# A change to a kernel

A Trainium2 kernel in Tile for eight cores. Each change is traced through the code before it is run; then its result is given, and at the end why.

## The inputs

From the reference program:

~~~python
D_MODEL = 1024
BATCH = 1
SEQ = 512
DEPTH = 2
CHUNK = 64
EPS = 1e-6
NEG_INF = -1e30
N_NORMS = 6
D_FF = 2816
FFN_RES = 0.5
ROPE_THETA = 10000.0
C_CONV = D_MODEL // 2
CONV_K = 31
H_DIFF = 4
HD_DIFF = 64
DV_DIFF = 2 * HD_DIFF
W_DIFF = H_DIFF * 2 * HD_DIFF
Q_BLOCK = 128
H_CH = 8
HD_CH = 64
W_CH = H_CH * HD_CH
PAST_CHUNKS = 8
BAND = (PAST_CHUNKS + 1) * CHUNK
REL_PAST_MAX = 256
REL_FUT_MAX = CHUNK - 1
N_REL = REL_PAST_MAX + REL_FUT_MAX + 1
N_BRANCH = 3
OFF_GLU = 0
OFF_DQ = OFF_GLU + 2 * C_CONV
OFF_DK = OFF_DQ + W_DIFF
OFF_DV = OFF_DK + W_DIFF
OFF_CQ = OFF_DV + W_DIFF
OFF_CK = OFF_CQ + W_CH
OFF_CV = OFF_CK + W_CH
OFF_GATE = OFF_CV + W_CH
D_IN = OFF_GATE + N_BRANCH * D_MODEL
kernel_name = "hybrid_gated_conv_diffattn_chunkattn_macaron"
_drawn_inputs = setup_float32
def setup_float32(seed: int = 0) -> dict:
    key = jax.random.key(0)
    ks = jax.random.split(key, 24)
    f32 = jnp.float32
    def w(k, shape, fan_in):
        return jax.random.normal(k, shape, f32) * fan_in ** -0.5
    x = jax.random.normal(ks[0], (BATCH, SEQ, D_MODEL), f32)
    norm_g = 1.0 + 0.05 * jax.random.normal(ks[1], (DEPTH, N_NORMS, D_MODEL), f32)
    ffn1_in = w(ks[2], (DEPTH, D_MODEL, 2 * D_FF), D_MODEL)
    ffn1_out = w(ks[3], (DEPTH, D_FF, D_MODEL), D_FF)
    w_in = w(ks[4], (DEPTH, D_MODEL, D_IN), D_MODEL)
    gate_b = 0.1 * jax.random.normal(ks[5], (DEPTH, N_BRANCH * D_MODEL), f32)
    conv_dw = w(ks[6], (DEPTH, CONV_K, C_CONV), CONV_K)
    conv_b = 0.02 * jax.random.normal(ks[7], (DEPTH, C_CONV), f32)
    conv_ln = jnp.stack([1.0 + 0.05 * jax.random.normal(ks[8], (DEPTH, C_CONV), f32),
                         0.02 * jax.random.normal(ks[9], (DEPTH, C_CONV), f32)], axis=1)
    w_conv_out = w(ks[10], (DEPTH, C_CONV, D_MODEL), C_CONV)
    diff_lambda = 0.1 * jax.random.normal(ks[11], (DEPTH, 4, HD_DIFF), f32)
    w_diff_out = w(ks[12], (DEPTH, W_DIFF, D_MODEL), W_DIFF)
    rel_bias = 0.2 * jax.random.normal(ks[13], (DEPTH, H_CH, N_REL), f32)
    w_chunk_out = w(ks[14], (DEPTH, W_CH, D_MODEL), W_CH)
    w_o = w(ks[15], (DEPTH, D_MODEL, D_MODEL), D_MODEL)
    ffn2_in = w(ks[16], (DEPTH, D_MODEL, 2 * D_FF), D_MODEL)
    ffn2_out = w(ks[17], (DEPTH, D_FF, D_MODEL), D_FF)
    return {"x": x, "norm_g": norm_g, "ffn1_in": ffn1_in, "ffn1_out": ffn1_out,
            "w_in": w_in, "gate_b": gate_b, "conv_dw": conv_dw, "conv_b": conv_b,
            "conv_ln": conv_ln, "w_conv_out": w_conv_out, "diff_lambda": diff_lambda,
            "w_diff_out": w_diff_out, "rel_bias": rel_bias, "w_chunk_out": w_chunk_out,
            "w_o": w_o, "ffn2_in": ffn2_in, "ffn2_out": ffn2_out}
def setup_float32(seed=0):
    import zlib
    import numpy as np
    out = dict(_drawn_inputs(seed))
    spreads = {}
    factors = {}
    for name, (base, spread) in spreads.items():
        noise = np.random.default_rng([zlib.crc32(name.encode()), seed]).standard_normal(out[name].shape)
        drawn = base * np.exp(spread * noise) if base else spread * noise
        out[name] = __import__('jax').numpy.asarray(drawn.astype(out[name].dtype))
    for name, factor in factors.items():
        out[name] = (out[name] * factor).astype(out[name].dtype)
    return out
def setup_inputs():
    return {k: jnp.asarray(v).astype(jnp.bfloat16) for k, v in setup_float32(0).items()}
~~~

## The kernel

This version passes the check below.

~~~python
import math
import numpy as np
import concourse.bass as bass
import concourse.tile as tile
from concourse import mybir
BF = mybir.dt.bfloat16
F32 = mybir.dt.float32
I32 = mybir.dt.int32
A = mybir.AluOpType
AF = mybir.ActivationFunctionType
AX = mybir.AxisListType
NCORE = 8
GROUPS = [list(range(NCORE))]
D = 1024
S = 512
NK = D // 128
DEPTH = 2
FF = 2816
FFC = FF // NCORE
FT = (128, 128, 96)
MB = 2
MT = S // MB
NS = 4
ST = S // NS
OT = ST // NCORE
EPS = 1e-6
NEG = -1e30
CONV_K = 31
NPAIR = 16
RK1, RK2, RF, RMAGIC = -3.14853568, 4.45648406, 0.43328845, 1597063007.0
ALL = ("core_a", "core_b", "hbm")
OFF_DQ, OFF_DK, OFF_DV = 1024, 1536, 2048
OFF_CQ, OFF_CK, OFF_CV, OFF_G = 2560, 3072, 3584, 4096
def input_shard_spec():
    return {
        "ffn1_out": (None, ALL, None),
        "ffn2_out": (None, ALL, None),
        "conv_dw": (None, None, ALL),
        "conv_b": (None, ALL),
        "w_conv_out": (None, None, ALL),
        "w_diff_out": (None, None, ALL),
        "w_chunk_out": (None, None, ALL),
        "rel_bias": (None, ALL, None),
        "w_o": (None, ALL, None),
    }
def _rope_tables():
    inv = (10000.0 ** (-np.arange(0, 64, 2, dtype=np.float32) / 64)).astype(np.float32)
    ang = np.arange(S, dtype=np.float32)[:, None] * inv[None, :]
    cos, sin = np.cos(ang).T, np.sin(ang).T
    return np.tile(cos, (4, 1)).astype(np.float32), np.tile(sin, (4, 1)).astype(np.float32)
def _rot_matrix():
    r = np.zeros((128, 128), np.float32)
    for b in (0, 64):
        for i in range(32):
            r[b + 32 + i, b + i] = -1.0
            r[b + i, b + 32 + i] = 1.0
    return r
def _diff_masks():
    m = np.zeros((2, 128, MT), np.float32)
    for u in range(2):
        q = (u * 128 + np.arange(128)) // 64
        k = np.arange(MT) // 64
        m[u][k[None, :] > q[:, None]] = NEG
    return m
def kernel(tc: tile.TileContext, ins: dict, outs: list) -> None:
    nc = tc.nc
    out = outs[0]
    eye = np.eye(128, dtype=np.float32)
    consts = np.concatenate([eye, eye[::-1], _rot_matrix()], axis=1)
    sel2 = np.concatenate([np.eye(64), np.eye(64)], axis=0)
    blk = np.kron(np.eye(2), np.ones((64, 64)))
    import ml_dtypes
    bfnp = ml_dtypes.bfloat16
    epsr = np.zeros((128, 2, 128), np.float32)
    for j, e in enumerate((D * EPS, 4 * D * EPS)):
        hi = np.float32(np.float32(e).astype(bfnp))
        epsr[0, j], epsr[1, j] = hi, e - hi
    consts = np.concatenate([consts, np.ones((128, 128)), blk / 512.0, sel2, epsr.reshape(128, 256)],
                            axis=1).astype(np.float32)
    c_dram = nc.inline_tensor(consts.astype(bfnp), name="c_mats")
    cosv, sinv = _rope_tables()
    cos_dram = nc.inline_tensor(cosv, name="c_cos")
    sin_dram = nc.inline_tensor(sinv, name="c_sin")
    msk_dram = nc.inline_tensor(_diff_masks().astype(bfnp), name="c_msk")
    ext_dram = [nc.dram_tensor(f"relext{l}", [1, 640], BF) for l in range(DEPTH)]
    from contextlib import ExitStack
    with ExitStack() as es:
        es.enter_context(nc.allow_non_contiguous_dma("strided parameter slices"))
        es.enter_context(nc.allow_low_precision("bf16 matmul operands"))
        cst = es.enter_context(tc.sbuf_pool(name="cst", bufs=1))
        wp = es.enter_context(tc.sbuf_pool(name="wp", bufs=1))
        sb = es.enter_context(tc.sbuf_pool(name="sb", bufs=2))
        ps = es.enter_context(tc.psum_pool(name="ps", bufs=8))
        def pt(shape=(128, 512), dt=F32, name="p"):
            return ps.tile(list(shape), dt, name=name, tag="p")
        xin = []
        for m in range(MB):
            t = sb.tile([128, 2, D], BF, name=f"xin{m}", tag=f"OG{m}", bufs=1)
            xin += [t[:, 0, :], t[:, 1, :]]
        cm = cst.tile([128, 7 * 128 + 64], BF, name="cm")
        par1 = cst.tile([104, 128], BF, name="par1")
        par2 = cst.tile([64, 128], BF, name="par2")
        xown = cst.tile([64, D], BF, name="xown")
        def load_x(i, eng=None):
            (eng or nc.scalar).dma_start(out=xin[i], in_=ins["x"][0, i * 128:(i + 1) * 128, :])
        load_x(0, nc.sync)
        load_x(1, nc.scalar)
        nc.sync.dma_start(out=par1[0:96, :], in_=ins["norm_g"][:, :, :].rearrange("l n (k c) -> (l n k) c", c=128))
        nc.scalar.dma_start(out=cm[:], in_=c_dram[:, :])
        pid = nc.sync.partition_id()
        gpid = nc.gpsimd.partition_id()
        apid = nc.scalar.partition_id()
        I = cm[:, 0:128]
        J = cm[:, 128:256]
        ROT = cm[:, 256:384]
        ONES = cm[:, 384:512]
        BLK = cm[:, 512:640]
        SEL2 = cm[:, 640:704]
        EPSR = [cm[0:2, 704:832], cm[0:2, 832:960]]
        wgu, wout, wmix, wa, wb, wc, wo = {}, {}, {}, {}, {}, {}, {}
        def load_now(pieces):
            for _, f, _ in pieces:
                f(nc.sync, pid)
        def load_ffn(l, which):
            w = wp.tile([128, NK, 2, FFC], BF, name=f"wgu{l}{which}", tag=f"wgu{which}")
            o = wp.tile([128, 3, D], BF, name=f"wout{l}{which}", tag=f"wout{which}")
            wgu[l, which], wout[l, which] = w, o
            src = ins[f"ffn{which}_in"][l].rearrange("(k p) c -> p k c", p=128)
            osrc = ins[f"ffn{which}_out"][l]
            res = []
            for gu in range(2):
                for kh in range(2):
                    res.append((1.1, lambda eng, p, gu=gu, kh=kh: eng.dma_start(
                        out=w[:, kh * 4:kh * 4 + 4, gu, :], in_=src[:, kh * 4:kh * 4 + 4, bass.ds(p * FFC + gu * FF, FFC)]), w[0:1, kh * 4, gu, 0:1]))
            res.append((1.6, lambda eng, p: eng.dma_start(out=o[:, 0:2, :], in_=osrc[0:256, :].rearrange("(k p) c -> p k c", p=128)), o[0:1, 0, 0:1]))
            res.append((0.6, lambda eng, p: eng.dma_start(out=o[0:96, 2, :], in_=osrc[256:352, :]), o[0:1, 2, 0:1]))
            return res
        MIXC = 1088
        def load_mix(l):
            w = wp.tile([128, NK, MIXC], BF, name=f"wmix{l}", tag="wmix")
            src = ins["w_in"][l].rearrange("(k p) c -> p k c", p=128)
            pieces = [
                (0, lambda p: p * 64, 64), (64, lambda p: p * 64 + 512, 64),
                (128, lambda p: (p // 2) * 128 + OFF_DQ, 128), (256, lambda p: (p // 2) * 128 + OFF_DK, 128),
                (384, lambda p: p * 64 + OFF_CQ, 64), (448, lambda p: p * 64 + OFF_CK, 64),
                (512, lambda p: (p // 2) * 128 + OFF_DV, 128), (640, lambda p: p * 64 + OFF_CV, 64),
                (704, lambda p: p * 128 + OFF_G, 128), (832, lambda p: p * 128 + OFF_G + 1024, 128),
                (960, lambda p: p * 128 + OFF_G + 2048, 128),
            ]
            wmix[l] = w
            a = wp.tile([128, NCORE, 128], BF, name=f"wa{l}", tag="wa")
            c = wp.tile([128, NCORE, 128], BF, name=f"wc{l}", tag="wc")
            b = wp.tile([128, 4, 128], BF, name=f"wb{l}", tag="wb")
            o = wp.tile([128, D], BF, name=f"wo{l}", tag="wo")
            wa[l], wb[l], wc[l], wo[l] = a, b, c, o
            res = []
            for (of, st, n) in pieces:
                res.append((n * 0.0115, lambda eng, p, of=of, st=st, n=n: eng.dma_start(out=w[:, :, of:of + n], in_=src[:, :, bass.ds(st(p), n)]), w[0:1, 0, of:of + 1]))
            res.append((0.7, lambda eng, p: eng.dma_start(out=b[:], in_=ins["w_diff_out"][l].rearrange("(h p) c -> p h c", p=128)), b[0:1, 0, 0:1]))
            for h in range(2):
                res.append((0.7, lambda eng, p, h=h: eng.dma_start(out=a[h * 64:h * 64 + 64], in_=ins["w_conv_out"][l].rearrange("(s p) c -> p s c", p=64)), a[h * 64:h * 64 + 1, 0, 0:1]))
                res.append((0.7, lambda eng, p, h=h: eng.dma_start(out=c[h * 64:h * 64 + 64], in_=ins["w_chunk_out"][l].rearrange("(s p) c -> p s c", p=64)), c[h * 64:h * 64 + 1, 0, 0:1]))
            res.append((0.8, lambda eng, p: eng.dma_start(out=o[:], in_=ins["w_o"][l]), o[0:1, 0:1]))
            return res
        wq = []
        def pump(us, after=None):
            while wq and us > 0:
                t, f, first_el = wq[0][1].pop(0)
                if after is not None:
                    nc.vector.tensor_copy(first_el, gate_src(after))
                f(nc.sync, pid)
                us -= t
                if not wq[0][1]:
                    wq.pop(0)
        def gate_src(t):
            ap = t[0:1]
            while len(ap.shape) > 2:
                ap = ap[:, 0]
            return ap[:, 0:1]
        def flush(key):
            while any(k == key for k, _ in wq):
                pump(0.1)
        cosk = cst.tile([128, S], F32, name="cosk")
        sink = cst.tile([128, S], F32, name="sink")
        maskd = cst.tile([128, MT], BF, name="maskd")
        lamv = cst.tile([128, DEPTH, 4, 64], BF, name="lamv")
        rb = cst.tile([1, DEPTH, 320], BF, name="rb")
        nc.gpsimd.memset(par2[32:64, :], 0.0)
        nc.gpsimd.dma_start(out=rb[:], in_=ins["rel_bias"][:, :, :].rearrange("l o r -> o l r"))
        xrows = ins["x"][0].rearrange("(j r t) d -> j r t d", r=NCORE, t=OT)
        for j in range(NS):
            nc.gpsimd.dma_start(out=xown[j * OT:(j + 1) * OT, :], in_=xrows[j, bass.ds(gpid, 1)].squeeze(0))
        for l in range(DEPTH):
            nc.scalar.dma_start(out=par1[96 + 3 * l:99 + 3 * l, :],
                                in_=ins["gate_b"][l, :].rearrange("(g c) -> g c", g=3)[:, bass.ds(apid * 128, 128)])
        for h in range(2):
            nc.gpsimd.dma_start(out=par1[102:104, h * 64:h * 64 + 64], in_=ins["conv_b"][:, :])
            nc.gpsimd.dma_start(out=par2[0:32, h * 64:h * 64 + 64],
                                in_=ins["conv_ln"][:, :, :].rearrange("l t (s c) -> (l t s) c", c=64))
        for l in range(DEPTH):
            nc.gpsimd.dma_start(out=par2[32 + 16 * l:48 + 16 * l, 0:64], in_=ins["conv_dw"][l, 0:31:2, :])
            nc.gpsimd.dma_start(out=par2[32 + 16 * l:47 + 16 * l, 64:128], in_=ins["conv_dw"][l, 1:31:2, :])
        Bt = [cst.tile([128, 512], BF, name=f"Bt{l}") for l in range(DEPTH)]
        for l in range(DEPTH):
            ext = cst.tile([1, 640], BF, name=f"ext{l}")
            nc.gpsimd.tensor_copy(ext[:, 0:256], rb[:, l, 319:320].to_broadcast([1, 256]))
            nc.gpsimd.tensor_copy(ext[:, 255:575], rb[:, l, ::-1])
            nc.gpsimd.tensor_copy(ext[:, 575:640], rb[:, l, 0:1].to_broadcast([1, 65]))
            nc.gpsimd.dma_start(out=ext_dram[l][:, :], in_=ext[:])
        for l in range(DEPTH):
            base = ext_dram[l][0:1, 0:512]
            nc.gpsimd.dma_start(out=Bt[l][:], in_=bass.AP(tensor=base.tensor, offset=base.offset, ap=[[1, 128], [1, 512]]))
            nc.gpsimd.memset(Bt[l][64:128, 448:512], NEG)
        first = load_ffn(0, 1)
        load_now(first[:4])
        load_x(2, nc.sync)
        load_x(3, nc.sync)
        load_now(first[4:])
        nc.sync.dma_start(out=cosk[:], in_=cos_dram[:, :])
        nc.sync.dma_start(out=sink[:], in_=sin_dram[:, :])
        nc.sync.dma_start(out=maskd[:], in_=msk_dram[bass.ds(pid % 2, 1), :, :].squeeze(0))
        nc.sync.dma_start(out=lamv[:].rearrange("p l a d -> p (l a d)"),
                            in_=ins["diff_lambda"][:, :, :].rearrange("l a d -> (l a d)").partition_broadcast(128))
        first = load_mix(0)
        load_now(first[:4])
        wq.append(((0, "mix"), first[4:]))
        wq.append(((0, 2), load_ffn(0, 2)))
        clock = [0.0]
        def mm(o, lhsT, rhs, start, stop, share=1, **kw):
            n = 1
            for d in rhs.shape[1:]:
                n *= d
            clock[0] += max(n, 40) / 1950.0 / share
            nc.tensor.matmul(o, lhsT, rhs, start=start, stop=stop, **kw)
        def tp(o, i_, ident):
            clock[0] += 0.066
            nc.tensor.transpose(o, i_, ident)
        def now(lat=0.0):
            return clock[0] + lat
        def run(threads):
            live = [[0.0, -1, i, g] for i, g in enumerate(threads)]
            def at(e):
                return e[0]() if callable(e[0]) else e[0]
            while live:
                times = [(at(e), e) for e in live]
                ready = [e for t, e in times if t <= clock[0] + 1e-9]
                if not ready:
                    clock[0] = min(t for t, _ in times)
                    assert clock[0] < 1e8
                    continue
                e = min(ready, key=lambda e: (e[1], e[2]))
                try:
                    e[0], e[1] = next(e[3])
                except StopIteration:
                    live.remove(e)
        def rsqrt(v, shape, name, bufs=2):
            y = sb.tile(shape, F32, name=f"{name}y", tag=f"{name}y", bufs=bufs)
            a = sb.tile(shape, F32, name=f"{name}a", tag=f"{name}a", bufs=bufs)
            nc.vector.tensor_scalar(y[:].bitcast(I32), v.bitcast(I32), -0.5, RMAGIC, op0=A.mult, op1=A.add)
            nc.vector.tensor_tensor(a[:], y[:], y[:], op=A.mult)
            nc.vector.tensor_tensor(a[:], a[:], v, op=A.mult)
            nc.vector.scalar_tensor_tensor(a[:], a[:], RK1, a[:], op0=A.add, op1=A.mult)
            nc.vector.scalar_tensor_tensor(y[:], a[:], RK2, y[:], op0=A.add, op1=A.mult)
            return y
        hT = [None] * MB
        hc = [None] * MB
        xres = [None] * NS
        ssx = [None] * NS
        g0T = [None] * NS
        gcol = cst.tile([128, DEPTH, 6, NK], F32, name="gcol")
        def prologue(j):
            G = sb.tile([128, NK, ST], BF, name=f"g0T{j}", tag=f"g0T{j}", bufs=1)
            xi = xin[j]
            hx = sb.tile([128, D], BF, name=f"hx{j}", tag=f"rs{j}", bufs=1)
            ss = sb.tile([128, 1], F32, name="ssx", tag="ssx")
            sq = sb.tile([128, D], BF, name="sqx", tag=("hc0", "hc1", "rs0", "rs1")[j], bufs=1)
            if j % 2 == 0:
                nc.scalar.activation(sq[:], xi, AF.Square, accum_out=ss[:])
            else:
                nc.vector.scalar_tensor_tensor(sq[:], xi, 1.0, xi, op0=A.mult, op1=A.mult, accum_out=ss[:])
            v = sb.tile([128, 1], F32, name="vx", tag="vx")
            nc.vector.tensor_scalar(v[:], ss[:], D * EPS, None, op0=A.add)
            r = rsqrt(v[:], [128, 1], "rx")
            nc.vector.tensor_scalar(hx[:], xi, r[:], None, op0=A.mult)
            yield now(0.0), 0
            for kq in range(2):
                p = pt([128, 4, ST], BF, name="ps_p")
                for k in range(4):
                    kk = kq * 4 + k
                    tp(p[:, k, :], hx[:, kk * 128:(kk + 1) * 128], I)
                nc.vector.tensor_tensor(G[:, kq * 4:kq * 4 + 4, :], p[:],
                                        gcol[:, 0, 0, kq * 4:kq * 4 + 4].unsqueeze(2).to_broadcast([128, 4, ST]), op=A.mult)
            g0T[j] = G
        gb05 = cst.tile([128, DEPTH, 3], F32, name="gb05")
        cbias = cst.tile([128, DEPTH], F32, name="cbias")
        lnp = cst.tile([128, DEPTH, 2, NCORE], F32, name="lnp")
        dwt = cst.tile([128, DEPTH, NPAIR], BF, name="dwt")
        nlam = cst.tile([128, DEPTH], F32, name="nlam")
        Dg = [cst.tile([128, NPAIR, 64], BF, name=f"Dg{l}") for l in range(DEPTH)]
        def params_a():
            pp1 = pt([128, 1024], BF, name="ps_pp1")
            tp(pp1[:, 0:96], par1[0:96, :], I[0:96, 0:96])
            gsrc = pp1[:, 0:96].rearrange("p (l n k) -> p l n k", l=DEPTH, n=6)
            for n, f in ((0, 32.0), (1, 16.0), (2, 32.0), (3, 32.0), (4, 32.0), (5, 16.0)):
                nc.vector.tensor_scalar(gcol[:, :, n, :], gsrc[:, :, n, :], f * RF, None, op0=A.mult)
        def params_b():
            pxo = pt([128, NK, NS * OT], BF, name="ps_pxo")
            for k in range(NK):
                tp(pxo[:, k, :], xown[:, k * 128:(k + 1) * 128], I[0:64, 0:64])
            sq = sb.tile([128, NK, NS * OT], BF, name="sqxo", tag="sqxo", bufs=1)
            nc.scalar.activation(sq[:], pxo[:], AF.Square)
            for j in range(NS):
                xres[j] = sb.tile([128, NK, OT], F32, name=f"xres{j}", tag=f"xres{j}")
                nc.vector.tensor_copy(xres[j][:], pxo[:, :, j * OT:(j + 1) * OT])
            ssx0 = cst.tile([128, NS, OT], F32, name="ssx0")
            p = pt(name="ps_x")
            sumsq_mm(p[:, 0:NS * OT], sq, 0)
            nc.vector.tensor_copy(ssx0[:].rearrange("p j t -> p (j t)"), p[:, 0:NS * OT])
            for j in range(NS):
                ssx[j] = ssx0[:, j]
        def params_c():
            pp2 = pt([128, 1024], BF, name="ps_pp2")
            tp(pp2[:, 0:104], par1[:, :], I[0:104, 0:104])
            tp(pp2[:, 104:168], par2[:, :], I[0:64, 0:64])
            nc.vector.tensor_scalar(gb05[:], pp2[:, 96:102].rearrange("p (l g) -> p l g", l=DEPTH), 0.5, None, op0=A.mult)
            nc.vector.tensor_copy(cbias[:], pp2[:, 102:104])
            lsrc = pp2[:, 104:136].rearrange("p (l t s) -> p l t s", l=DEPTH, t=2)
            for t, f in ((0, 0.5 * RF), (1, 0.5)):
                nc.vector.tensor_scalar(lnp[:, :, t], lsrc[:, :, t], f, None, op0=A.mult)
            nc.vector.tensor_scalar(dwt[:], pp2[:, 136:168].rearrange("p (l t) -> p l t", l=DEPTH), 0.5, None, op0=A.mult)
            for l in range(DEPTH):
                nc.gpsimd.tensor_tensor(Dg[l][:], SEL2.unsqueeze(1).to_broadcast([128, NPAIR, 64]),
                                        dwt[:, l, :].unsqueeze(2).to_broadcast([128, NPAIR, 64]), op=A.mult)
            lpr = cst.tile([128, DEPTH, 2, 64], F32, name="lpr")
            lsum = cst.tile([128, DEPTH, 2], F32, name="lsum")
            lexp = cst.tile([128, DEPTH, 2], F32, name="lexp")
            nc.vector.tensor_tensor(lpr[:], lamv[:, :, 0::2, :], lamv[:, :, 1::2, :], op=A.mult)
            nc.vector.tensor_reduce(lsum[:], lpr[:], axis=AX.X, op=A.add)
            nc.scalar.activation(lexp[:], lsum[:], AF.Exp)
            for l in range(DEPTH):
                li = 0.8 - 0.6 * math.exp(-0.3 * l)
                nc.vector.scalar_tensor_tensor(nlam[:, l:l + 1], lexp[:, l, 1:2], -li, lexp[:, l, 0:1], op0=A.add, op1=A.subtract)
        Z, KD, CK, VB = {}, {}, {}, {}
        for l in range(DEPTH):
            Z[l] = cst.tile([128, S + 32], BF, name=f"Z{l}")
            KD[l] = cst.tile([128, S], BF, name=f"KD{l}")
            CK[l] = cst.tile([64, S], BF, name=f"CK{l}")
            VB[l] = cst.tile([128, 4, 192], BF, name=f"VB{l}")
        def hk(m, k):
            return hT[m][:, :, k, :]
        def hks(j, l, which, k):
            if l == 0 and which == 1:
                return g0T[j][:, k, :]
            s = j % 2
            return hT[j // 2][:, s * NCORE:(s + 1) * NCORE, k, :]
        def send_partials(j, P):
            R = sb.tile([128, NCORE, NK, OT], BF, name=f"rs{j}", tag=f"rs{j}", bufs=1)
            with tc.collective(replica_groups=GROUPS, shared_outs=[R[:]], sems=1, stream=f"s{j}") as cc:
                inc = cc.remote_dma_broadcast_einops(R[:], P[:], remote_sem=cc.sems[0], rearrange="R p S k t -> S p R k t")
                cc.wait_inc(cc.sems[0], inc, acquire=[R[:]])
            return R
        def sumsq_mm(o, sq, eps=None):
            n = o.shape[1]
            if eps is not None:
                mm(o, EPSR[eps], ONES[0:2, 0:n], start=True, stop=False)
            for k in range(NK):
                mm(o, ONES, sq[:, k], start=(eps is None and k == 0), stop=(k == NK - 1))
        def bc(col):
            return col.unsqueeze(2).to_broadcast([128, NK, OT])
        def post(j, P, gpost, gpre):
            m, s = j // 2, j % 2
            R = send_partials(j, P)
            x = xres[j]
            last = gpre is None
            if not last:
                xgp = sb.tile([128, NK, OT], F32, name=f"xgp{j}", tag=f"xgp{j}", bufs=1)
                nc.gpsimd.tensor_tensor(xgp[:], x[:], bc(gpre), op=A.mult)
            yield now(2.6), 0
            Y = pt(name=f"ps_Y{j}")
            for r_ in range(NCORE):
                mm(Y[:, 0:NK * OT], I, R[:, r_].rearrange("p k t -> p (k t)"), start=(r_ == 0), stop=(r_ == NCORE - 1))
            Yv = Y[:, 0:NK * OT].rearrange("p (k t) -> p k t", t=OT)
            sq = sb.tile([128, NK, OT], BF, name=f"sq{j}", tag=f"sq{j}", bufs=1)
            nc.scalar.activation(sq[:], Yv, AF.Square)
            yg = sb.tile([128, NK, OT], F32, name=f"yg{j}", tag=f"yg{j}", bufs=1)
            nc.vector.tensor_tensor(yg[:], Yv, bc(gpost), op=A.mult)
            pump(1.0, yg)
            if not last:
                cross = sb.tile([128, NK, 2, OT], BF, name=f"cr{j}", tag=f"cr{j}", bufs=1)
                nc.vector.tensor_tensor(cross[:, :, 0, :], x[:], yg[:], op=A.mult)
                nc.scalar.activation(cross[:, :, 1, :], yg[:], AF.Square)
                ygg = sb.tile([128, NK, OT], F32, name=f"ygg{j}", tag=f"ygg{j}", bufs=1)
                nc.gpsimd.tensor_tensor(ygg[:], yg[:], bc(gpre), op=A.mult)
            yield now(0.5), 0
            ps1 = pt(name=f"ps_n{j}")
            sumsq_mm(ps1[:, 0:OT], sq, 1)
            r = rsqrt(ps1[:, 0:OT], [128, OT], f"r{j}")
            rb_ = r[:].unsqueeze(1).to_broadcast([128, NK, OT])
            if last:
                nc.vector.tensor_tensor(yg[:], yg[:], rb_, op=A.mult)
                nc.vector.tensor_tensor(xfin[m][:, :, s, :], x[:], yg[:], op=A.add)
                return
            yield now(0.3), 0
            pq = pt(name=f"ps_q{j}")
            sumsq_mm(pq[:, 0:2 * OT], cross)
            nc.gpsimd.tensor_tensor(ygg[:], ygg[:], rb_, op=A.mult)
            nc.gpsimd.tensor_tensor(xgp[:], xgp[:], ygg[:], op=A.add)
            st = sb.tile([128, 3, OT], F32, name=f"st{j}", tag=f"st{j}")
            nc.vector.tensor_tensor(st[:, 0], pq[:, OT:2 * OT], r[:], op=A.mult)
            nc.vector.scalar_tensor_tensor(st[:, 1], pq[:, 0:OT], 2.0, r[:], op0=A.mult, op1=A.mult)
            nc.vector.tensor_tensor(st[:, 0], st[:, 0], r[:], op=A.mult)
            nc.vector.tensor_tensor(st[:, 1], st[:, 1], ssx[j], op=A.add)
            nc.vector.tensor_tensor(st[:, 2], st[:, 0], st[:, 1], op=A.add)
            ssx[j] = st[:, 2]
            r2 = rsqrt(st[:, 2], [128, OT], f"r{j}")
            yield now(2.7), 0
            h = sb.tile([128, NK, OT], BF, name=f"h{j}", tag=f"h{j}")
            nc.vector.tensor_tensor(h[:], xgp[:], r2[:].unsqueeze(1).to_broadcast([128, NK, OT]), op=A.mult)
            if s == 0:
                hT[m] = sb.tile([128, 2 * NCORE, NK, OT], BF, name=f"hT{m}", tag=f"hT{m}", bufs=1)
            G = hT[m][:, s * NCORE:(s + 1) * NCORE]
            with tc.collective(replica_groups=GROUPS, shared_outs=[G], sems=1, stream=f"s{j}") as cc:
                inc = cc.remote_dma_broadcast_einops(G, h[:], remote_sem=cc.sems[0], repeat="R p k t -> S p R k t")
                cc.wait_inc(cc.sems[0], inc, acquire=[G])
            xn = sb.tile([128, NK, OT], F32, name=f"xres{j}", tag=f"xres{j}")
            nc.gpsimd.tensor_tensor(yg[:], yg[:], rb_, op=A.mult)
            nc.gpsimd.tensor_tensor(xn[:], x[:], yg[:], op=A.add)
            xres[j] = xn
            yield now(2.6), 1
        def evac_partials(p, P, jq):
            nc.scalar.activation(P[:, :, 4 * jq:4 * jq + 4, :].rearrange("p s j t -> p j s t"),
                                 p[:].rearrange("p (j s t) -> p j s t", j=4, t=OT), AF.Copy)
        def ffn(j, l, which):
            w, wo_ = wgu[l, which], wout[l, which]
            hid = sb.tile([128, 3, ST], BF, name=f"hid{j}", tag=f"hid{j}", bufs=1)
            def proj_in(o, gu, i):
                n = FT[i]
                for k in range(NK):
                    mm(o, w[:, k, gu, i * 128:i * 128 + n], hks(j, l, which, k), start=(k == 0), stop=(k == NK - 1))
            def glu(n, a, b, pg, pu_):
                t = sb.tile([128, 2 * ST], BF, name="ft", tag="ft")
                s_ = sb.tile([128, 2 * ST], F32, name="fs", tag="fs")
                nn = (b - a) * ST
                nc.scalar.activation(t[0:n, 0:nn], pg, AF.Tanh, scale=0.5)
                nc.vector.scalar_tensor_tensor(s_[0:n, 0:nn], t[0:n, 0:nn], 1.0, pg, op0=A.add, op1=A.mult)
                if pu_ is not None:
                    nc.vector.tensor_tensor(hid[0:n, a:b, :].rearrange("p i t -> p (i t)"), s_[0:n, 0:nn], pu_, op=A.mult)
                return s_
            p2 = pt(name=f"ps_fa{j}")
            proj_in(p2[0:96, 0:ST], 0, 2)
            proj_in(p2[0:96, ST:2 * ST], 1, 2)
            glu(96, 2, 3, p2[0:96, 0:ST], p2[0:96, ST:2 * ST])
            yield now(), 1
            pg = pt(name=f"ps_fg{j}")
            for i in range(2):
                proj_in(pg[:, i * ST:(i + 1) * ST], 0, i)
            s_ = glu(128, 0, 2, pg[:, 0:2 * ST], None)
            if l == 0 and which == 1:
                pump(2.5, s_)
            yield now(), 1
            pu = pt(name=f"ps_fu{j}")
            for i in range(2):
                proj_in(pu[:, i * ST:(i + 1) * ST], 1, i)
            nc.vector.tensor_tensor(hid[:, 0:2, :].rearrange("p i t -> p (i t)"), s_[:, 0:2 * ST], pu[:, 0:2 * ST], op=A.mult)
            yield now(0.6), 1
            P = sb.tile([128, NCORE, NK, OT], BF, name=f"P{j}", tag=f"P{j}", bufs=1)
            for jq in range(2):
                p = pt(name=f"ps_fo{j}")
                for q in range(4):
                    jj = 4 * jq + q
                    for i in (2, 0, 1):
                        n = FT[i]
                        mm(p[:, q * ST:(q + 1) * ST], wo_[0:n, i, jj * 128:(jj + 1) * 128], hid[0:n, i, :],
                           start=(i == 2), stop=(i == 1))
                evac_partials(p, P, jq)
                if jq == 0:
                    yield now(), 1
            return P
        def proj(m, l, o, n):
            p = pt(name=f"ps_proj{m}_{o}")
            for k in range(NK):
                mm(p[0:n, 0:MT], wmix[l][:, k, o:o + n], hk(m, k), start=(k == 0), stop=(k == NK - 1))
            return p
        def softmax(sp, nk, name):
            nm = sb.tile([128, 1], F32, name=f"{name}nm", tag=f"{name}nm")
            nc.vector.tensor_reduce(nm[:], sp[:, 0:nk], axis=AX.X, op=A.max, negate=True)
            e = sb.tile([128, 512], BF, name=f"{name}e", tag=f"{name}e")
            sm = sb.tile([128, 1], F32, name=f"{name}s", tag=f"{name}s")
            nc.scalar.activation(e[:, 0:nk], sp[:, 0:nk], AF.Exp, bias=nm[:], accum_out=sm[:])
            return e, sm
        def transposed(a, nk, da, eng, b_=None, db=None):
            p = pt([128, 4, 128], name="ps_tr")
            nb = nk // 128
            for b in range(nb):
                mm(p[:, b, :], a[:, b * 128:(b + 1) * 128], da, start=True, stop=b_ is None)
                if b_ is not None:
                    mm(p[:, b, :], b_[:, b * 128:(b + 1) * 128], db, start=False, stop=True)
            t = sb.tile([128, 4, 128], BF, name="aT", tag="aT", bufs=3)
            if eng == 0:
                nc.vector.tensor_copy(t[:, 0:nb], p[:, 0:nb])
            else:
                nc.scalar.activation(t[:, 0:nb], p[:, 0:nb], AF.Copy)
            return t
        def mixer(m, l):
            t0 = m * MT
            li = 0.8 - 0.6 * math.exp(-0.3 * l)
            cfac = 1.0 - li
            T = sb.tile([128, 3, MT], BF, name="T", tag="T")
            hcm = sb.tile([128, NK, MT], BF, name=f"hc{m}", tag=f"hc{m}", bufs=1)
            def gate(g):
                p = proj(m, l, 704 + g * 128, 128)
                nc.scalar.activation(T[:, g, :], p[:, 0:MT], AF.Tanh, scale=0.5, bias=gb05[:, l, g:g + 1])
            p = proj(m, l, 0, 128)
            tg = sb.tile([64, MT], BF, name="tg", tag="tg")
            nc.scalar.activation(tg[:], p[64:128, 0:MT], AF.Tanh, scale=0.5)
            nc.vector.scalar_tensor_tensor(Z[l][0:64, 30 + t0:30 + t0 + MT], tg[:], 1.0, p[0:64, 0:MT], op0=A.add, op1=A.mult)
            nc.vector.tensor_copy(Z[l][64:128, 29 + t0:29 + t0 + MT], Z[l][0:64, 30 + t0:30 + t0 + MT])
            z_rdy = now(1.4)
            pump(1.0, Z[l][64:128, 29 + t0:29 + t0 + MT])
            yield now(), 1
            for s_ in range(2):
                nc.gpsimd.tensor_copy(hcm[:, :, s_ * ST:(s_ + 1) * ST].rearrange("p k (r t) -> p r k t", t=OT),
                                      hT[m][:, s_ * NCORE:(s_ + 1) * NCORE])
            pqk = pt([128, 2, MT], name=f"ps_qk{m}")
            for j, o in enumerate((128, 256)):
                for k in range(NK):
                    mm(pqk[:, j, :], wmix[l][:, k, o:o + 128], hk(m, k), start=(k == 0), stop=(k == NK - 1))
            qc = sb.tile([128, 2, MT], BF, name="qc", tag="qc")
            qs = sb.tile([128, 2, MT], BF, name="qs", tag="qs")
            nc.vector.tensor_tensor(qc[:], pqk[:], cosk[:, t0:t0 + MT].unsqueeze(1).to_broadcast([128, 2, MT]), op=A.mult)
            nc.vector.tensor_tensor(qs[:], pqk[:], sink[:, t0:t0 + MT].unsqueeze(1).to_broadcast([128, 2, MT]), op=A.mult)
            rope_t = now(1.5)
            yield max(now(), z_rdy), 1
            cv = pt(name=f"ps_cv{m}")
            for t in range(NPAIR):
                for h in range(2):
                    st = t0 + h * 128 + 2 * t
                    mm(cv[h * 64:h * 64 + 64, 0:128], Dg[l][:, t, :], Z[l][:, st:st + 128],
                       start=(t == 0), stop=(t == NPAIR - 1), share=2)
            zp = sb.tile([128, NCORE, 16], BF, name="zp", tag="zp")
            nc.scalar.activation(zp[:].rearrange("p s t -> p (s t)"), cv[:, 0:128], AF.Identity, bias=cbias[:, l:l + 1])
            ZR = sb.tile([128, NCORE, 16], BF, name=f"ZR{m}", tag=f"ZR{m}", bufs=1)
            with tc.collective(replica_groups=GROUPS, shared_outs=[ZR[:]], sems=1, stream=f"z{m}") as cc:
                inc = cc.remote_dma_broadcast_einops(ZR[:], zp[:], remote_sem=cc.sems[0], rearrange="R p S t -> S p R t")
                cc.wait_inc(cc.sems[0], inc, acquire=[ZR[:]])
            z_t = now()
            pc = proj(m, l, 384, 128)
            CQ = sb.tile([64, MT], BF, name="CQ", tag="CQ")
            nc.scalar.activation(CQ[:], pc[0:64, 0:MT], AF.Copy, scale=0.125)
            nc.scalar.activation(CK[l][:, t0:t0 + MT], pc[64:128, 0:MT], AF.Copy)
            yield max(now(), rope_t), 1
            pr = pt([128, 2, MT], name=f"ps_pr{m}")
            for j in range(2):
                mm(pr[:, j, :], I, qc[:, j, :], start=True, stop=False)
                mm(pr[:, j, :], ROT, qs[:, j, :], start=False, stop=True)
            Q = sb.tile([128, 128], BF, name="Q", tag="Q")
            nc.scalar.activation(Q[:], pr[:, 0, bass.ds((apid % 2) * 128, 128)], AF.Copy, scale=0.125)
            nc.scalar.activation(KD[l][:, t0:t0 + MT], pr[:, 1, :], AF.Copy)
            rot_t = now(0.8)
            yield now(), 1
            cs = []
            for qt in range(2):
                g = 2 * m + qt
                nk = 128 * (g + 1)
                s_ = pt(name=f"ps_s{m}")
                mm(s_[:, 0:nk], J, Bt[l][:, (3 - g) * 128:512], start=True, stop=False)
                mm(s_[:, 0:nk], CQ[:, qt * 128:(qt + 1) * 128], CK[l][:, 0:nk], start=False, stop=True)
                e, sm = softmax(s_, nk, f"c{qt}")
                r = sb.tile([128, 1], F32, name=f"c{qt}r", tag=f"c{qt}r")
                nc.vector.reciprocal(r[:], sm[:])
                dg = sb.tile([128, 128], BF, name=f"dg{qt}", tag=f"dg{qt}")
                nc.vector.tensor_scalar(dg[:], I, r[:], None, op0=A.mult)
                cs.append((e, dg))
            cs_t = now(2.2)
            yield max(now(), rot_t), 0
            pay = sb.tile([128, 2, 128], BF, name="pay", tag="pay")
            nk = MT * (m + 1)
            sp = [pt(name=f"ps_d0{m}"), pt(name=f"ps_d1{m}")]
            for c in range(2):
                mm(sp[c][:, 0:nk], Q[c * 64:c * 64 + 64, :], KD[l][c * 64:c * 64 + 64, 0:nk], start=True, stop=False, share=2)
            for c in range(2):
                mm(sp[c][:, t0:t0 + MT], I, maskd[:], start=False, stop=True)
            e0, s0 = softmax(sp[0], nk, "d0")
            e1, s1 = softmax(sp[1], nk, "d1")
            r1 = sb.tile([128, 1], F32, name="d1r", tag="d1r")
            nc.vector.reciprocal(r1[:], s1[:])
            nc.vector.scalar_tensor_tensor(r1[:], r1[:], s0[:], nlam[:, l:l + 1], op0=A.mult, op1=A.mult)
            dd = sb.tile([128, 128], BF, name="dd", tag="dd")
            nc.vector.tensor_scalar(dd[:], I, r1[:], None, op0=A.mult)
            s0sq = sb.tile([128, 1], F32, name="s0sq", tag="s0sq")
            nc.vector.scalar_tensor_tensor(s0sq[:], s0[:], EPS / (cfac * RF) ** 2, s0[:], op0=A.mult, op1=A.mult)
            ds_t = now(2.8)
            yield now(), 1
            pv = pt(name=f"ps_pv{m}")
            for tt in range(2):
                for k in range(NK):
                    mm(pv[:, tt * 192:(tt + 1) * 192], hcm[:, k, tt * 128:(tt + 1) * 128], wmix[l][:, k, 512:704],
                       start=(k == 0), stop=(k == NK - 1))
            nc.scalar.activation(VB[l][:, 2 * m:2 * m + 2, :].rearrange("p a c -> p (a c)"), pv[:, 0:384], AF.Copy)
            yield now(), 1
            gate(0)
            yield max(now(), z_t + 3.2), 0
            zsq = sb.tile([128, NCORE, 16], BF, name="zsq", tag="zsqs")
            nc.scalar.activation(zsq[:], ZR[:], AF.Square)
            pst = pt([128, 2, 16], name=f"ps_st{m}")
            for s in range(NCORE):
                mm(pst[:, 0, :], BLK, ZR[:, s, :], start=(s == 0), stop=(s == NCORE - 1))
            yield now(0.2), 0
            for s in range(NCORE):
                mm(pst[:, 1, :], BLK, zsq[:, s, :], start=(s == 0), stop=(s == NCORE - 1))
            zm = sb.tile([128, 16], F32, name="zm", tag="zm")
            var = sb.tile([128, 16], F32, name="var", tag="var")
            nc.vector.tensor_copy(zm[:], pst[:, 0, :])
            nc.vector.tensor_tensor(var[:], zm[:], zm[:], op=A.mult)
            nc.vector.tensor_tensor(var[:], pst[:, 1, :], var[:], op=A.subtract)
            nc.vector.tensor_scalar(var[:], var[:], 0.0, EPS, op0=A.max, op1=A.add)
            zr = rsqrt(var[:], [128, 16], "zr")
            zc = sb.tile([128, NCORE, 16], F32, name="zcs", tag="zcs")
            nc.vector.tensor_tensor(zc[:], ZR[:], zm[:].unsqueeze(1).to_broadcast([128, NCORE, 16]), op=A.subtract)
            nc.vector.tensor_tensor(zc[:], zc[:], zr[:].unsqueeze(1).to_broadcast([128, NCORE, 16]), op=A.mult)
            nc.vector.tensor_tensor(zc[:], zc[:], lnp[:, l, 0, :].unsqueeze(2).to_broadcast([128, NCORE, 16]), op=A.mult)
            nc.vector.tensor_tensor(zc[:], zc[:], lnp[:, l, 1, :].unsqueeze(2).to_broadcast([128, NCORE, 16]), op=A.add)
            zt = sb.tile([128, NCORE, 16], F32, name="zts", tag="zts")
            nc.scalar.activation(zt[:], zc[:], AF.Tanh)
            zs = sb.tile([128, NCORE, 16], BF, name="zss", tag="zss")
            nc.vector.scalar_tensor_tensor(zs[:], zt[:], 1.0, zc[:], op0=A.add, op1=A.mult)
            ZS = sb.tile([128, NCORE, NCORE, 16], BF, name=f"ZS{m}", tag=f"ZG{m}", bufs=1)
            with tc.collective(replica_groups=GROUPS, shared_outs=[ZS[:]], sems=1, stream=f"z{m}") as cc:
                inc = cc.remote_dma_broadcast_einops(ZS[:], zs[:], remote_sem=cc.sems[0], repeat="R p s t -> S p R s t")
                cc.wait_inc(cc.sems[0], inc, acquire=[ZS[:]])
            zs_t = now(4.0 + 3.4)
            yield max(now(), cs_t), 0
            aTs = [transposed(cs[qt][0], 128 * (2 * m + qt + 1), cs[qt][1], 1) for qt in range(2)]
            yield max(now(), ds_t), 0
            aT = transposed(e0, nk, I, 1, e1, dd)
            poc_t = now(0.5)
            yield now(), 1
            gate(1)
            yield max(now(), poc_t), 0
            poc = pt(name=f"ps_oc{m}")
            for b in range(2 * m + 2):
                for qt in range(2):
                    g = 2 * m + qt
                    if b <= g:
                        mm(poc[qt * 64:qt * 64 + 64, 0:128], VB[l][:, b, 128:192], aTs[qt][:, b, :],
                           start=(b == 0), stop=(b == g), share=2)
            nc.vector.tensor_copy(pay[:, 1, :], poc[:, 0:128])
            po = pt(name=f"ps_po{m}")
            for b in range(nk // 128):
                mm(po[:, 0:128], aT[:, b, :], VB[l][:, b, 0:128], start=(b == 0), stop=(b == nk // 128 - 1))
            osq = sb.tile([128, 128], BF, name="osq", tag="osq")
            oss = sb.tile([128, 1], F32, name="oss", tag="oss")
            nc.scalar.activation(osq[:], po[:, 0:128], AF.Square, accum_out=oss[:])
            ov = sb.tile([128, 1], F32, name="ov", tag="ov")
            nc.vector.scalar_tensor_tensor(ov[:], oss[:], 1.0 / (128 * (cfac * RF) ** 2), s0sq[:], op0=A.mult, op1=A.add)
            orr = rsqrt(ov[:], [128, 1], "od")
            on = sb.tile([128, 128], BF, name="on", tag="on")
            nc.vector.tensor_scalar(on[:], po[:, 0:128], orr[:], None, op0=A.mult)
            po_t = now(2.2)
            yield now(), 1
            gate(2)
            yield max(now(), po_t), 0
            pot = pt([128, 1024], BF, name=f"ps_ot{m}")
            tp(pot[:, 0:128], on[:], I)
            nc.scalar.activation(pay[:, 0, :], pot[:, 0:128], AF.Copy)
            OG = sb.tile([128, NCORE, 2, 128], BF, name=f"OG{m}", tag=f"OG{m}", bufs=1)
            with tc.collective(replica_groups=GROUPS, shared_outs=[OG[:]], sems=1, stream=f"s{m}") as cc:
                inc = cc.remote_dma_broadcast_einops(OG[:], pay[:], remote_sem=cc.sems[0], repeat="R p b t -> S p R b t")
                cc.wait_inc(cc.sems[0], inc, acquire=[OG[:]])
            og_t = now(3.4)
            yield max(now(), zs_t), 0
            mx = sb.tile([128, MT], F32, name="mx", tag="mx", bufs=1)
            mb_ = sb.tile([128, MT], F32, name="mb_", tag="mb_", bufs=1)
            mc = sb.tile([128, MT], F32, name="mc", tag="mc", bufs=1)
            mix = sb.tile([128, MT], BF, name="mix", tag="mix")
            def half_proj(w, src):
                ph = [pt(name="ps_h0"), pt(name="ps_h1")]
                for s in range(NCORE):
                    for h in range(2):
                        mm(ph[h][:, 0:128], w[h * 64:h * 64 + 64, s, :], src(h, s), start=(s == 0), stop=(s == NCORE - 1), share=2)
                return ph
            def gated(o, g, ph):
                for h in range(2):
                    nc.vector.scalar_tensor_tensor(o[:, h * 128:(h + 1) * 128], T[:, g, h * 128:(h + 1) * 128], 1.0, ph[h][:, 0:128],
                                                   op0=A.add, op1=A.mult)
            gated(mx, 0, half_proj(wa[l], lambda h, s: ZS[h * 64:h * 64 + 64, :, s, :]))
            yield max(now(), og_t), 0
            pb = pt(name=f"ps_pb{m}")
            for h in range(4):
                mm(pb[:, 0:MT], wb[l][:, h, :], OG[:, 2 * h:2 * h + 2, 0, :], start=(h == 0), stop=(h == 3))
            nc.vector.scalar_tensor_tensor(mb_[:], T[:, 1, :], 1.0, pb[:, 0:MT], op0=A.add, op1=A.mult)
            nc.vector.tensor_tensor(mb_[:], mx[:], mb_[:], op=A.add)
            gated(mc, 2, half_proj(wc[l], lambda h, s: OG[h * 64:h * 64 + 64, s, 1, :]))
            nc.vector.tensor_tensor(mix[:], mc[:], mb_[:], op=A.add)
            yield now(1.3), 0
            for s_ in range(2):
                P = sb.tile([128, NCORE, NK, OT], BF, name=f"P{2 * m + s_}", tag=f"P{2 * m + s_}", bufs=1)
                for jq in range(2):
                    p = pt(name=f"ps_wo{m}")
                    for q in range(4):
                        jj = 4 * jq + q
                        mm(p[:, q * ST:(q + 1) * ST], wo[l][:, jj * 128:(jj + 1) * 128], mix[:, s_ * ST:(s_ + 1) * ST],
                           start=True, stop=True)
                    evac_partials(p, P, jq)
                mixP[m, l, s_] = P
        mixP = {}
        nready = {}
        xfin = [sb.tile([128, NK, 2, OT], BF, name=f"xf{m}", tag=f"xf{m}", bufs=1) for m in range(MB)]
        def finish(m):
            p = pt([128, 2, 128], BF, name="ps_p")
            for k in range(NK):
                q, k2 = k // 2, k % 2
                mm(p[q * 32:q * 32 + 32, k2, :], xfin[m][:, k].rearrange("p s t -> p (s t)"), I, start=True, stop=True, is_transpose=True)
            f = sb.tile([128, 256], BF, name="fo", tag="fo")
            nc.vector.tensor_copy(f[:], p[:].rearrange("p a b -> p (a b)"))
            FG = sb.tile([128, NCORE, 256], BF, name=f"FG{m}", tag=f"OG{m}", bufs=1)
            with tc.collective(replica_groups=GROUPS, shared_outs=[FG[:]], sems=1, stream=f"s{2 * m}") as cc:
                inc = cc.remote_dma_broadcast_einops(FG[:], f[:], remote_sem=cc.sems[0], repeat="R p c -> S p R c")
                cc.wait_inc(cc.sems[0], inc, acquire=[FG[:]])
            ov = out[0, m * MT:(m + 1) * MT, :].rearrange("(s r t) d -> s t r d", s=2, t=OT)
            for q in range(4):
                for s_ in range(2):
                    eng = nc.sync if s_ == 0 else nc.scalar
                    eng.dma_start(out=ov[s_, :, :, q * 256:(q + 1) * 256], in_=FG[q * 32 + s_ * OT:q * 32 + (s_ + 1) * OT])
        finished = {}
        def stage_done(l, what):
            finished[l, what] = finished.get((l, what), 0) + 1
            if finished[l, what] == (MB if what == "mix" else NS) and l + 1 < DEPTH:
                if what == "mix":
                    wq.append(((l + 1, what), load_mix(l + 1)))
                else:
                    wq.append(((l + 1, what), load_ffn(l + 1, what)))
        def joined(key, n):
            return lambda: 0.0 if nready.get(key, 0) >= n else 1e9
        def mark(key):
            nready[key] = nready.get(key, 0) + 1
        def stream(j):
            m, s = j // 2, j % 2
            yield 3.0 * j, 0
            if j:
                yield from prologue(j)
                yield now(1.6), 1
            for l in range(DEPTH):
                flush((l, 1))
                P = yield from ffn(j, l, 1)
                stage_done(l, 1)
                yield from post(j, P, gcol[:, l, 1, :], gcol[:, l, 2, :])
                mark(("h", m, l))
                if s == 0:
                    yield joined(("h", m, l), 2), 1
                    flush((l, "mix"))
                    yield from mixer(m, l)
                    stage_done(l, "mix")
                    mark(("mix", m, l))
                else:
                    yield joined(("mix", m, l), 1), 0
                yield from post(j, mixP[m, l, s], gcol[:, l, 3, :], gcol[:, l, 4, :])
                flush((l, 2))
                P = yield from ffn(j, l, 2)
                stage_done(l, 2)
                yield from post(j, P, gcol[:, l, 5, :], gcol[:, l + 1, 0, :] if l + 1 < DEPTH else None)
            mark(("x", m))
            if s == 1:
                yield joined(("x", m), 2), 0
                yield now(2.2), 0
                finish(m)
        def setup():
            yield 2.5, 0
            params_b()
            for l in range(DEPTH):
                nc.gpsimd.memset(Z[l][:], 0.0)
            yield 16.0, 0
            params_c()
        with tc.manual_schedule(engines={mybir.EngineType.PE, mybir.EngineType.Pool}):
            params_a()
            for _ in prologue(0):
                pass
            run([stream(j) for j in range(NS)] + [setup()])
~~~

## The check

Each version is built for the chip and then run in the instruction-level simulator with its race detector on. The run must end, and the outputs must be finite and agree with the reference within bounds. A version can fail by a data race, a semaphore race, a deadlock, NaN or inf, wrong values, a read of memory that it has not written, or a refusal by the build. The simulator fills memory that was never written with NaN and refuses most reads of bytes that still belong to an earlier tile. Tile gives a tile its slot at its first write; tiles of one tag take their slots in the order in which the code first writes them, while other ready work may be reordered; a deadlock over slots is found when the kernel is built.

## Change 1, to the kernel above

~~~diff
--- before.py
+++ after.py
@@ -237,6 +237,7 @@
             nc.tensor.transpose(o, i_, ident)
         def now(lat=0.0):
             return clock[0] + lat
+        prog = {}
         def run(threads):
             live = [[0.0, -1, i, g] for i, g in enumerate(threads)]
             def at(e):
@@ -248,7 +249,7 @@
                     clock[0] = min(t for t, _ in times)
                     assert clock[0] < 1e8
                     continue
-                e = min(ready, key=lambda e: (e[1], e[2]))
+                e = min(ready, key=lambda e: (e[1], prog.get(e[2], 0), e[2]))
                 try:
                     e[0], e[1] = next(e[3])
                 except StopIteration:
@@ -262,7 +263,7 @@
             nc.vector.scalar_tensor_tensor(a[:], a[:], RK1, a[:], op0=A.add, op1=A.mult)
             nc.vector.scalar_tensor_tensor(y[:], a[:], RK2, y[:], op0=A.add, op1=A.mult)
             return y
-        hT = [None] * MB
+        hT = [cst.tile([128, 2 * NCORE, NK, OT], BF, name=f"hT{m}") for m in range(MB)]
         hc = [None] * MB
         xres = [None] * NS
         ssx = [None] * NS
@@ -416,8 +417,6 @@
             yield now(2.7), 0
             h = sb.tile([128, NK, OT], BF, name=f"h{j}", tag=f"h{j}")
             nc.vector.tensor_tensor(h[:], xgp[:], r2[:].unsqueeze(1).to_broadcast([128, NK, OT]), op=A.mult)
-            if s == 0:
-                hT[m] = sb.tile([128, 2 * NCORE, NK, OT], BF, name=f"hT{m}", tag=f"hT{m}", bufs=1)
             G = hT[m][:, s * NCORE:(s + 1) * NCORE]
             with tc.collective(replica_groups=GROUPS, shared_outs=[G], sems=1, stream=f"s{j}") as cc:
                 inc = cc.remote_dma_broadcast_einops(G, h[:], remote_sem=cc.sems[0], repeat="R p k t -> S p R k t")
@@ -741,6 +740,7 @@
                 yield from prologue(j)
                 yield now(1.6), 1
             for l in range(DEPTH):
+                prog[j] = 3 * l
                 flush((l, 1))
                 P = yield from ffn(j, l, 1)
                 stage_done(l, 1)
@@ -748,6 +748,7 @@
                 mark(("h", m, l))
                 if s == 0:
                     yield joined(("h", m, l), 2), 1
+                    prog[j] = 3 * l + 1
                     flush((l, "mix"))
                     yield from mixer(m, l)
                     stage_done(l, "mix")
@@ -755,6 +756,7 @@
                 else:
                     yield joined(("mix", m, l), 1), 0
                 yield from post(j, mixP[m, l, s], gcol[:, l, 3, :], gcol[:, l, 4, :])
+                prog[j] = 3 * l + 2
                 flush((l, 2))
                 P = yield from ffn(j, l, 2)
                 stage_done(l, 2)
~~~

### Trace

1. Hunks in order.
   - `prog = {}` is a build-time dict.
   - `run` now picks the ready thread by `(e[1], prog.get(e[2], 0), e[2])`, so the traced order of PE and Pool work may move.
   - `hT` becomes two `cst` tiles, hT0 and hT1, of shape [128, 16, 8, 16] BF.
   - `post` loses the `if s == 0:` allocation in tag `hT{m}` (bufs=1).
   - `stream` sets `prog[j]` to 3l, 3l+1 (s == 0 only) and 3l+2.

2. Space and names. One hT holds 16·8·16·2 = 4096 bytes per partition. Two leave `sb` (bufs=1) and two enter `cst` (bufs=1), so growth is zero. Names carry m, as `Dg{l}` and `Bt{l}` do in the same pool. `cst` is defined before the new line, and NK and OT are module constants.

3. Key legality. `e[2]` is the enumerate index; streams are 0..3, so `prog[j]` matches the thread. `setup` is index 4 and gets 0. The last key element is unique, so there are no ties; the generator `e[3]` is not in the key, so generators are never compared.

4. Is every hT byte written before it is read? For l=0, which=1, `hks` returns `g0T[j]`. The mixer reads all 16 rows through `hk`, after `joined(("h", m, l), 2)`; each mark follows a whole `post`, hence both halves' `wait_inc(... acquire=[G])`. Rows 0-7 come from s=0 and 8-15 from s=1. All are written.

5. Can a half be overwritten in trace before its old value is used? Take m=0.
   - First trip: post(0) and post(1) after ffn1 write the two halves, and the mixer reads both.
   - Stream 1 holds at `joined(("mix", m, l), 1)`, so its next G write is traced after every `hk` read. Stream 0's is after its own mixer.
   - Middle: ffn2 reads only half s through `hks`, then the same stream's post rewrites that half; l=1 ffn1 reads it, and post rewrites it for mixer 1.
   - Last: `gpre` is None and returns early, with no G write.

   Every rewrite follows its readers in trace.

6. The removed allocation also took away a slot release that waited for every reader of the old tile. What orders peers' remote writes now? The same tile keeps an access history: PE reads of G precede the next collective whose `shared_outs=[G]`, a WAR on that slice. Tile places semaphores for such dependencies. How the collective turns this into ready signals to peers is not printed; the declared `shared_outs` and `acquire` name exactly the rewritten slice. The printed lines show no undeclared access.

7. Weight keys. Can a thread flush a key not yet queued, giving a missing `wmix[1]`? `(1,"mix")` is appended when both l=0 mixers finish; `(1,1)` and `(1,2)` after four FFNs. The new key favours the laggard among ready threads of equal priority: stream 0 in ffn2 has 2, mixer 1 has 1 and goes first. That narrows the lead rather than widening it. Reloads of one tag are queued only after all readers are traced.

8. Slots under the new order: `fs` has bufs=2, and `s_` lives across a yield between gate and up projections. Could three FFNs nest? A suspended FFN is overtaken at priority 1 only by a smaller (prog, index). Stream 0 at prog 3 can be overtaken by stream 2 at prog 2, making two holders, but stream 3 at prog 2 loses the tie to stream 2. Three would need stream 1 suspended by stream 0 and then stream 2. Stream 0 leads stream 1 out of each mixer, and a stream 1 still in ffn2 at prog 2 outranks stream 0 at prog 3. No such nest appears, though the model clock was not run in full.

9. `aT` (bufs=3) and `mx` (bufs=1) matter when mixers overlap. Two mixers of the same layer have equal prog, so index decides as before. Mixer 0's `poc` stays ahead of mixer 1's in PE order, and it frees two `aTs` slots without needing any later tile. Mixers of different layers would need mixer 0 at l=1 beside mixer 1 at l=0; step 7's loading excludes that.

10. Collective streams. OG1 uses `s1`, shared with thread 1's posts. The builder runs the same trace for all cores, so their relative order, though moved, is identical everywhere. `sems=1` is requested per collective, and no `wait_inc` changed.

11. Weighing. No certain fault was found. The riskiest access is the remote broadcast into a reused `G`, closed by `shared_outs=[G]` with the trace order from `joined(("mix", m, l), 1)`. The next risk is a slot deadlock on `fs` from reordering. Forecast: the version should pass.

Verdict before the run: it passes the check (chance of passing: 77 in 100).

### Result

The version passed the check.

## Why change 1 passed

A near version read memory that it had not written, or went out of bounds:

~~~text
concourse.bass_interp.WorkerFailure: Worker process crashed during simulation: 1 (exit code 1), 2 (exit code 1), 3 (exit code 1), 7 (exit code 1)
Worker 1 raised RuntimeError: Attempt to read data for sbuf tensor hT0_1922 (id: 296) accessed memory that's potentially conflicting with
- hT0_696 (line 421, id: 113)
~~~

From that version to this one:

~~~diff
--- before.py
+++ after.py
@@ -264,5 +264,5 @@
             nc.vector.scalar_tensor_tensor(y[:], a[:], RK2, y[:], op0=A.add, op1=A.mult)
             return y
-        hT = [None] * MB
+        hT = [cst.tile([128, 2 * NCORE, NK, OT], BF, name=f"hT{m}") for m in range(MB)]
         hc = [None] * MB
         xres = [None] * NS
@@ -418,6 +418,4 @@
             h = sb.tile([128, NK, OT], BF, name=f"h{j}", tag=f"h{j}")
             nc.vector.tensor_tensor(h[:], xgp[:], r2[:].unsqueeze(1).to_broadcast([128, NK, OT]), op=A.mult)
-            if s == 0:
-                hT[m] = sb.tile([128, 2 * NCORE, NK, OT], BF, name=f"hT{m}", tag=f"hT{m}", bufs=1)
             G = hT[m][:, s * NCORE:(s + 1) * NCORE]
             with tc.collective(replica_groups=GROUPS, shared_outs=[G], sems=1, stream=f"s{j}") as cc:
~~~

The change is safe if stream 0 and stream 1 always mean the same buffer by `hT[0]`, however `run` interleaves them. `hT = [cst.tile(...) for m in range(MB)]` secures that: one tile per m, with stream j touching only `hT[m][:, s * NCORE:(s + 1) * NCORE]` in `post` and `hks`. Only the mixer reads all 16 rows, through `hk` and the copies into `hcm`, and `joined(("h", m, l), 2)` and `joined(("mix", m, l), 1)` bracket it. `shared_outs=[G]` and `acquire=[G]` name the reused half.

The near version kept `if s == 0: hT[m] = sb.tile(...)`. Each `post` of stream 0 with a `gpre` rebinds `hT[0]` at build time. If stream 0 gets a post ahead, stream 1's `hks` looks up rows 8..15 in a new tile it has not filled; if stream 1 posts first, its half goes into the old tile. Either fits the message: a read of `hT0_1922` meets bytes still of `hT0_696`. The message does not say which one occurred.

The allocation also stands in the starting kernel. There the key was `(e[1], e[2])`, which picks stream 0 before stream 1 at a tie. With `prog`, both streams enter the post after mixer 0 at l=0 at one clock value, and stream 1, still at 0, goes before stream 0 at 1: the second order. The rule comes from the code plus the message: a Python rebinding shared by two generators is resolved in trace order.

On a chip. No chip run of this version is shown, and a pass in the simulator leaves that open.

The trace in hindsight. Step 5 decided it: each stream rewrites only its own half, after its readers in trace; step 4 covers the writes before the first mixer read. Neither names the rebinding hazard that the removed `if s == 0:` carried; step 6 saw in it only a lost slot release.

Step 8 is false in "Three would need stream 1 suspended by stream 0 and then stream 2": at equal priority and prog 2, stream 3 overtaken by stream 2 and then by stream 1 also gives three holders under the key. Its "Stream 0 leads stream 1 out of each mixer" is false too: in the post after mixer 0 at l=0 both wait for the same time, and stream 1 at prog 0 is picked before stream 0 at prog 1. The passed build settles that no slot deadlock arose.

Step 6 rests on left-out collective internals, step 8 on an unrun clock. The passed build settles step 8's doubt for this schedule; the pass settles step 6's only in the simulator.

To carry over. When a change alters the build-time order of interleaved generators, check every Python variable that one generator rebinds to a new tile while another fills or reads part of it; a fixed tile with disjoint halves removes that dependence.
